# A change to a kernel

A Trainium2 kernel in Tile. Each change is traced through the code before it is run; then its result is given, and at the end why.

## The inputs

From the reference program:

~~~python
D_MODEL = 1024
BATCH = 1
SEQ = 512
DEPTH = 2
N_MIXERS = 2
N_A_LAYERS = (DEPTH + 1) // 2
N_B_LAYERS = DEPTH // 2
DIL_CONFIGS = ((128, 1), (512, 4), (2048, 16))
N_GROUPS = len(DIL_CONFIGS)
A_HEADS = 8
A_HEAD_DIM = 128
A_WIDTH = A_HEADS * A_HEAD_DIM
A_QKV_COLS = 3 * N_GROUPS * A_WIDTH
B_HEADS = 8
Q_LORA = 256
KV_LORA = 128
NOPE_DIM = 128
ROPE_DIM = 64
V_DIM = 128
QK_DIM = NOPE_DIM + ROPE_DIM
B_IN_COLS = Q_LORA + KV_LORA + ROPE_DIM
D_FF = 4 * D_MODEL
ROPE_THETA = 10000.0
EPS = 1e-6
Q_BLOCK = 128
NEG_FILL = -1e30
kernel_name = "hybrid_dilated_mla_encoder"
_drawn_inputs = setup_inputs
def setup_inputs(seed: int = 0) -> dict:
    key = jax.random.key(seed)
    ks = jax.random.split(key, 16)
    def w(k, shape, fan_in):
        return jax.random.normal(k, shape, jnp.float32) * (fan_in ** -0.5)
    def gain(k, shape):
        return 1.0 + 0.05 * jax.random.normal(k, shape, jnp.float32)
    return {
        "x": jax.random.normal(ks[0], (BATCH, SEQ, D_MODEL), jnp.float32),
        "norm_mix": gain(ks[1], (DEPTH, D_MODEL)),
        "norm_ffn": gain(ks[2], (DEPTH, D_MODEL)),
        "a_w_qkv": w(ks[3], (N_A_LAYERS, D_MODEL, A_QKV_COLS), D_MODEL),
        "a_q_gain": gain(ks[4], (N_A_LAYERS, N_GROUPS, A_HEAD_DIM)),
        "a_k_gain": gain(ks[5], (N_A_LAYERS, N_GROUPS, A_HEAD_DIM)),
        "a_w_o": w(ks[6], (N_A_LAYERS, A_WIDTH, D_MODEL), A_WIDTH),
        "b_w_in": w(ks[7], (N_B_LAYERS, D_MODEL, B_IN_COLS), D_MODEL),
        "b_q_a_gain": gain(ks[8], (N_B_LAYERS, Q_LORA)),
        "b_w_qb": w(ks[9], (N_B_LAYERS, Q_LORA, B_HEADS * QK_DIM), Q_LORA),
        "b_kv_a_gain": gain(ks[10], (N_B_LAYERS, KV_LORA)),
        "b_w_kvb": w(ks[11], (N_B_LAYERS, KV_LORA, B_HEADS * (NOPE_DIM + V_DIM)), KV_LORA),
        "b_q_gain": gain(ks[12], (N_B_LAYERS, QK_DIM)),
        "b_k_gain": gain(ks[13], (N_B_LAYERS, QK_DIM)),
        "b_w_o": w(ks[14], (N_B_LAYERS, B_HEADS * V_DIM, D_MODEL), B_HEADS * V_DIM),
        "ffn_w1": w(jax.random.fold_in(ks[15], 0), (DEPTH, D_MODEL, D_FF), D_MODEL),
        "ffn_w2": w(jax.random.fold_in(ks[15], 1), (DEPTH, D_FF, D_MODEL), D_FF),
    }
def setup_inputs(seed=0):
    import zlib
    import numpy as np
    out = dict(_drawn_inputs(seed))
    spreads = {}
    factors = {'norm_mix': 3.711,
     'a_q_gain': 8.0,
     'a_k_gain': 8.0,
     'b_q_a_gain': 8.0,
     'b_kv_a_gain': 4.39,
     'b_q_gain': 8.0,
     'b_k_gain': 8.0}
    for name, (base, spread) in spreads.items():
        noise = np.random.default_rng([zlib.crc32(name.encode()), seed]).standard_normal(out[name].shape)
        drawn = base * np.exp(spread * noise) if base else spread * noise
        out[name] = __import__('jax').numpy.asarray(drawn.astype(out[name].dtype))
    for name, factor in factors.items():
        out[name] = (out[name] * factor).astype(out[name].dtype)
    return out
~~~

## The kernel

This version passes the check below. Parts that the changes do not touch are left out, as marked.

~~~python
import math
from contextlib import ExitStack
import numpy as np
import concourse.bass as bass
import concourse.tile as tile
from concourse import mybir
from concourse._compat import with_exitstack
F32 = mybir.dt.float32
F32R = mybir.dt.float32r
AF = mybir.ActivationFunctionType
ALU = mybir.AluOpType
AX = mybir.AxisListType
PSUM = bass.MemoryType.PSUM
P = 128
S = 512
NT = S // P
D = 1024
KD = D // P
NG = 3
HA = 8
HB = 8
DH = 128
QL, KVL, RD = 256, 128, 64
QKD = DH + RD
# ... lines 25 to 29 left out
SCALE_B = 1.0 / math.sqrt(QKD)
# ... lines 31 to 35 left out
C_COSA = C_SINB + NT * 32
C_SINA = C_COSA + NT * 64
# ... lines 38 to 45 left out
C_KEEP = C_COSA
# ... lines 47 to 70 left out
def encoder_kernel(ctx: ExitStack, tc: tile.TileContext, x, norm_mix, norm_ffn, a_w_qkv, a_q_gain, a_k_gain,
                   a_w_o, b_w_in, b_q_a_gain, b_w_qb, b_kv_a_gain, b_w_kvb, b_q_gain, b_k_gain, b_w_o,
                   ffn_w1, ffn_w2, consts, out):
    nc = tc.nc
    V, A, G, PE = nc.vector, nc.scalar, nc.gpsimd, nc.tensor
    uid = [0]
    def nm(s):
        uid[0] += 1
        return f"{s}_{uid[0]}"
    x_v = x[0].rearrange("(m r) d -> m r d", r=NT)
    out_v = out[0].rearrange("(m r) d -> m r d", r=NT)
    cpool = ctx.enter_context(tc.tile_pool(name="cpool", bufs=1))
    big = ctx.enter_context(tc.tile_pool(name="big", bufs=1))
    wp = ctx.enter_context(tc.tile_pool(name="wp", bufs=4))
    gp = ctx.enter_context(tc.tile_pool(name="gp", bufs=1))
    st = ctx.enter_context(tc.tile_pool(name="st", bufs=6))
    acc_p = ctx.enter_context(tc.tile_pool(name="acc_p", bufs=4, space=PSUM))
# ... lines 88 to 94 stand in the diff
    def transpose(o, i):
        PE.transpose(o, i, ident)
    def rstd_of(ss, n, dim, name):
        v = st.tile([P, 8], F32, tag="rs_v", name=nm("rs_v"))
        G.tensor_scalar(v[:, :n], ss, 1.0 / dim, EPS, op0=ALU.mult, op1=ALU.add)
# ... lines 100 to 118 stand in the diff
        kt0 = 0
        for gi, g in enumerate(groups):
# ... lines 121 to 143 stand in the diff
            return [(ah, hi[:, :n], sl), (ah, lo[:, :n], sl), (al, hi[:, :n], sl)]
        return mm
# ... lines 146 to 154 stand in the diff
        for half in range(2):
            tp = tp_p.tile([P, 512], F32, tag="tp", name=nm("tp"))
            for j in range(4):
                transpose(tp[:, j * P:(j + 1) * P], xn[:, (half * 4 + j) * P:(half * 4 + j + 1) * P])
            hi = hT[:, half * 4:half * 4 + 4, 0, r * P:(r + 1) * P]
            lo = hT[:, half * 4:half * 4 + 4, 1, r * P:(r + 1) * P]
            tv = tp.rearrange("p (k t) -> p k t", k=4)
            A.activation(hi, tv, AF.Copy)
            V.tensor_tensor(lo, tv, hi.bitcast(F32), op=ALU.subtract)
    def gain_table(src, n, name):
        t = gp.tile([P, D], F32, tag="gain", name=nm(name))
        nc.sync.dma_start(t[:, :n], src.partition_broadcast(P))
        return t
    def new_hT():
# ... lines 169 to 182 stand in the diff
            tc.tile_pool(name="adram", bufs=2, space=bass.MemoryType.DRAM) as ad:
        ca = ap_.tile([P, C_ALL - C_KEEP], F32, name="ca")
        nc.sync.dma_start(ca, consts[:, C_KEEP:C_ALL])
        def cc(a, b):
            return ca[:, a - C_KEEP:b - C_KEEP]
        cosA = cc(C_COSA, C_SINA).rearrange("p (r d) -> p r d", r=NT)
        sinA = cc(C_SINA, C_M1).rearrange("p (r d) -> p r d", r=NT)
        m1, m2 = cc(C_M1, C_M2), cc(C_M2, C_M0)
        m0 = cc(C_M0, C_SEL).rearrange("p (i k) -> p i k", i=NT)
        sel, r4, sel2, i4 = cc(C_SEL, C_R4), cc(C_R4, C_SEL2), cc(C_SEL2, C_I4), cc(C_I4, C_ALL)
# ... lines 193 to 210 stand in the diff
                a4 = acc.rearrange("p (c d) -> p c d", c=4)
                a5 = acc.rearrange("p (t h d) -> p t h d", t=2, h=2)
                ss = st.tile([P, 8], F32, tag="qss", name=nm("qss"))
                junk = aw.tile([P, P], F32, tag="junk", name=nm("junk"), bufs=1)
                for c in range(4):
                    A.activation(junk, a4[:, c], AF.Square, accum_out=ss[:, c:c + 1])
                t1 = aw.tile([P, 4, DH], F32, tag="t1", name=nm("t1"))
                t2 = aw.tile([P, 4, DH], F32, tag="t2", name=nm("t2"))
                t15 = t1.rearrange("p (t h) d -> p t h d", t=2)
                t25 = t2.rearrange("p (t h) d -> p t h d", t=2)
                V.tensor_tensor(t15, a5, cosg[g][:, r].unsqueeze(2).broadcast_to([P, 2, 2, DH]), op=ALU.mult)
                for hf in range(2):
                    o_ = 64 - hf * 64
                    V.tensor_tensor(t25[:, :, :, hf * 64:hf * 64 + 64], a5[:, :, :, o_:o_ + 64],
                                    sing[g][:, r, :, o_:o_ + 64].unsqueeze(2).broadcast_to([P, 2, 2, 64]),
                                    op=ALU.mult)
                rs = rstd_of(ss[:, 0:4], 4, DH, "qrs")
                G.tensor_tensor(t1, t1, t2, op=ALU.add)
                G.tensor_tensor(t1, t1, rs.unsqueeze(2).broadcast_to([P, 4, DH]), op=ALU.mult)
                tp = tp_p.tile([P, 512], F32, tag="tp", name=nm("tp"))
                for c in range(4):
                    transpose(tp[:, c * P:(c + 1) * P], t1[:, c])
                tv = tp.rearrange("p (c t) -> p c t", c=4)
                if g == 0:
                    dst = qkT.rearrange("p c (m r) -> p c m r", r=NT)[:, :, :, r]
# ... lines 236 to 243 stand in the diff
                for part in range(2 if g == 0 else 1):
                    sc = sc_p.tile([P, 512], F32, tag="sc", name=nm("sc"))
                    pt = Pt[g][h]
                    if g == 0:
                        for ii in range(2):
                            i = 2 * part + ii
                            q_i = qT[:, i * P:(i + 1) * P]
                            PE.matmul(sc[:, ii * 256:ii * 256 + 128], lhsT=q_i, rhs=kT[:, i * P:(i + 1) * P],
                                      start=True, stop=True)
                            base, step = SEG_A[i], SEG_B[i] - SEG_A[i]
                            for s_, off in ((0, SEG_A[i]), (1, SEG_B[i])):
                                PE.matmul(sc[:, ii * 256 + 128 + 64 * s_:ii * 256 + 192 + 64 * s_], lhsT=q_i,
                                          rhs=kT[:, off:off + 64], start=True, stop=True)
                        sv = sc.rearrange("p (i k) -> p i k", i=2)
                        pv = pt[:, 2 * part:2 * part + 2, :]
                        V.tensor_tensor(pv, sv, m0[:, 2 * part:2 * part + 2, :], op=ALU.add)
# ... lines 260 to 276 left out
            vt = aw.tile([P, NT, NG, DH], F32, tag="vt", name=nm("vt"))
            def evac(r, acc):
                A.activation(vt[:, r], acc[:, :384].rearrange("p (g d) -> p g d", g=NG), AF.Copy)
# ... lines 280 to 289 left out
            ps = sc_p.tile([P, 512], F32, tag="sc", name=nm("scm"))
# ... lines 291 to 295 left out
            mx = st.tile([P, 2, NT], F32, tag="mx", name=nm("mx"), bufs=2)
# ... lines 297 to 315 left out
            ps2 = sc_p.tile([P, 512], F32, tag="sc", name=nm("scm"))
# ... lines 317 to 324 left out
        def pv(b, h, Pt, vt, v0n, v0c):
            pts = []
            for g in (1, 2):
                tp = tp_p.tile([P, 512], F32, tag="tp", name=nm("tp"))
                for r in range(NT):
                    transpose(tp[:, r * P:(r + 1) * P], Pt[g][h][:, r])
                pT = aw.tile([P, 512], F32, tag="pT", name=nm("pT"), bufs=4)
                V.tensor_copy(pT, tp)
                pts.append(pT)
            for part in range(2):
                tp = tp_p.tile([P, 512], F32, tag="tp", name=nm("tp"))
                for i in range(NT):
                    transpose(tp[:, i * P:(i + 1) * P], Pt[0][h][:, i, part * P:(part + 1) * P])
                pT = aw.tile([P, 512], F32, tag="pT", name=nm("pT"), bufs=4)
                A.activation(pT.rearrange("p (i r j) -> p i r j", i=NT, r=NT),
                             tp.rearrange("p (i j r) -> p i r j", i=NT, r=NT), AF.Copy)
                pts.append(pT)
            o = sc_p.tile([P, 512], F32, tag="sc", name=nm("sco"))
            ov = o.rearrange("p (r m) -> p r m", r=NT)
            for r in range(NT):
                for g in (1, 2):
                    PE.matmul(o[:, r * P:(r + 1) * P], lhsT=vt[:, r, g], rhs=pts[g - 1][:, r * P:(r + 1) * P],
                              start=(r == 0 and g == 1), stop=False, skip_group_check=True)
            for i in range(NT):
                for part, vv in ((0, v0n), (1, v0c)):
                    PE.matmul(ov[:, :, 32 * i:32 * i + 32], lhsT=vv[:, i, h], rhs=pts[2 + part][:, i * P:(i + 1) * P],
                              start=False, stop=(i == NT - 1 and part == 1), skip_group_check=True)
            V.tensor_copy(oT[:, 2 * b + h], o)
        for b in range(HA // 2):
# ... lines 354 to 361 stand in the diff
            v0c = ap_.tile([P, NT, 2, DH], F32, tag="v0c", name=nm("v0c"))
            nc.sync.dma_start(v0n, vd.rearrange("(i p) (h d) -> p i h d", p=P, h=2))
# ... lines 364 to 369 stand in the diff
    def project(oT_hl, w, resid, gain_src, hT_n, pool, g_name):
        gain = gain_table(gain_src, D, g_name)
        for c in range(2):
            def evac(r, acc, c=c):
                sl = resid[:, r, 512 * c:512 * c + 512]
                V.tensor_tensor(sl, sl, acc, op=ALU.add)
                if c == 1:
                    norm_tile(r, resid[:, r], gain, hT_n, pool)
            run_block(w_units(w, 512 * c, 512), [1, 1, 1, 1] if c == 0 else [4], 512, act_stationary(oT_hl, 512), evac)
    def mlp(w1, w2, hT_m, resid, pool, done):
        for half in range(2):
            a2 = pool.tile([P, 16, 2, S], F32R, tag="a2", name=nm("a2"))
# ... lines 382 to 401 stand in the diff
                    V.tensor_tensor(sl, sl, acc, op=ALU.add)
                    if half == 1 and c == 1:
                        done(r)
# ... lines 405 to 419 stand in the diff
        def done0(r):
# ... lines 421 to 435 stand in the diff
            gn = bp.tile([P, 2], F32, name="gn")
            for t, src in enumerate((b_q_gain, b_k_gain)):
                nc.sync.dma_start(gr[:, t], src[0, DH:QKD].partition_broadcast(P))
                nc.sync.dma_start(gn[:, t:t + 1], src[0, 0:DH].unsqueeze(1))
            cgB = bp.tile([P, NT, 2, RD], F32, name="cgB")
            sgB = bp.tile([P, NT, 2, RD], F32, name="sgB")
            for t in range(2):
                for hf in range(2):
                    gb = gr[:, t, hf * 32:hf * 32 + 32].unsqueeze(1).broadcast_to([P, NT, 32])
                    G.tensor_tensor(cgB[:, :, t, hf * 32:hf * 32 + 32], cosB, gb, op=ALU.mult)
                    G.tensor_tensor(sgB[:, :, t, hf * 32:hf * 32 + 32], sinB, gb, op=ALU.mult)
            G.tensor_scalar(sgB[:, :, :, 32:64], sgB[:, :, :, 32:64], -1.0, None, op0=ALU.mult)
            cT = bp.tile([P, 3, 2, S], F32R, name="cT")
            krr = bp.tile([P, NT, RD], F32, name="krr")
            ssr = bp.tile([P, NT], F32, name="ssr")
            def evac_lat(r, acc):
                junk = bw.tile([P, QL], F32, tag="junkb", name=nm("junkb"), bufs=1)
                ss = st.tile([P, 8], F32, tag="lss", name=nm("lss"))
# ... lines 454 to 458 left out
                G.tensor_scalar(v[:, 1:2], ss[:, 1:2], 1.0 / KVL, EPS, op0=ALU.mult, op1=ALU.add)
                rs = st.tile([P, 8], F32, tag="lrs", name=nm("lrs"))
                G.tensor_tensor(rs[:, 0:2], v[:, 0:2], nhalf[:, 0:2], op=ALU.pow)
                cn = bw.tile([P, QL + KVL], F32, tag="cn", name=nm("cn"))
                V.scalar_tensor_tensor(cn[:, 0:QL], acc[:, 0:QL], rs[:, 0:1], gl[:, 0:QL], op0=ALU.mult, op1=ALU.mult)
                V.scalar_tensor_tensor(cn[:, QL:384], acc[:, QL:384], rs[:, 1:2], gl[:, QL:384], op0=ALU.mult,
                                       op1=ALU.mult)
                t2 = bw.tile([P, RD], F32, tag="kr2", name=nm("kr2"))
                V.tensor_tensor(krr[:, r], acc[:, 384:448], cgB[:, r, 1], op=ALU.mult)
                V.tensor_tensor(t2[:, 0:32], acc[:, 416:448], sgB[:, r, 1, 32:64], op=ALU.mult)
                V.tensor_tensor(t2[:, 32:64], acc[:, 384:416], sgB[:, r, 1, 0:32], op=ALU.mult)
                G.tensor_tensor(krr[:, r], krr[:, r], t2, op=ALU.add)
                tp = tp_p.tile([P, 512], F32, tag="tp", name=nm("tp"))
                for j in range(3):
                    transpose(tp[:, j * P:(j + 1) * P], cn[:, j * P:(j + 1) * P])
                tv = tp[:, :384].rearrange("p (k t) -> p k t", k=3)
# ... lines 475 to 578 stand in the diff
        with tc.tile_pool(name="bn", bufs=1, reuse_waits="tile") as bn:
            project(oB, b_w_o[0], resid, norm_ffn[1:2, :].rearrange("o d -> (o d)"), hT, bn, "g_ffn1")
    with tc.tile_pool(name="mlp1", bufs=1, reuse_waits="tile") as mp:
        mlp(ffn_w1[1], ffn_w2[1], hT, resid, mp, lambda r: nc.sync.dma_start(out_v[:, r, :], resid[:, r]))
_INS = ['x', 'norm_mix', 'norm_ffn', 'a_w_qkv', 'a_q_gain', 'a_k_gain', 'a_w_o', 'b_w_in', 'b_q_a_gain', 'b_w_qb',
        'b_kv_a_gain', 'b_w_kvb', 'b_q_gain', 'b_k_gain', 'b_w_o', 'ffn_w1', 'ffn_w2']
_OUTS = [((1, 512, 1024), 'float32')]
def kernel(**inputs):
    import numpy as _np
    import concourse.bacc as _bacc
    import concourse.tile as _tile
    from concourse import mybir as _mybir
    from concourse.bass_utils import run_bass_kernel_spmd as _run
    nc = _bacc.Bacc("TRN2", target_bir_lowering=False, num_devices=1)
    arrays, args = {}, []
    for name in _INS:
        a = _np.ascontiguousarray(inputs[name])
        arrays[f"in_{name}_dram"] = a
        args.append(nc.dram_tensor(f"in_{name}_dram", a.shape, _mybir.dt.from_np(a.dtype), kind="ExternalInput").ap())
    c = shape_constants()
    arrays["in_consts_dram"] = c
    args.append(nc.dram_tensor("in_consts_dram", c.shape, _mybir.dt.from_np(c.dtype), kind="ExternalInput").ap())
# ... lines 601 to 607 stand in the diff
    return got[0]
~~~

## The check

Each version is built for the chip and then run in the instruction-level simulator with its race detector on. The run must end, and the outputs must be finite and agree with the reference within bounds. A version can fail by a data race, a semaphore race, a deadlock, NaN or inf, wrong values, a read of memory that it has not written, or a refusal by the build. The simulator fills memory that was never written with NaN and refuses most reads of bytes that still belong to an earlier tile. Tile gives a tile its slot at its first write; tiles of one tag take their slots in the order in which the code first writes them, while other ready work may be reordered; a deadlock over slots is found when the kernel is built.

## Change 1, to the kernel above

~~~diff
--- before.py
+++ after.py
@@ -88,7 +88,6 @@
     tp_p = ctx.enter_context(tc.tile_pool(name="tp_p", bufs=2, space=PSUM))
     sc_p = ctx.enter_context(tc.tile_pool(name="sc_p", bufs=2, space=PSUM))
     ck = cpool.tile([P, C_KEEP], F32, name="ck")
-    nc.sync.dma_start(ck, consts[:, 0:C_KEEP])
     ident = ck[:, C_ID:C_ID + P]
     nhalf = cpool.tile([P, 8], F32, name="nhalf")
     V.memset(nhalf, -0.5)
@@ -100,19 +99,25 @@
         r = st.tile([P, 8], F32, tag=name, name=nm(name))
         G.tensor_tensor(r[:, :n], v[:, :n], nhalf[:, :n], op=ALU.pow)
         return r[:, :n]
-    def load_unit(src, nk, dims, n):
+    early = {}
+    def load_raw(src, nk, dims, n):
         raw = wp.tile([P, 2, 512], F32, tag="raw", name=nm("raw"), bufs=3)
-        hi = wp.tile([P, 2, 512], F32R, tag="whi", name=nm("whi"))
-        lo = wp.tile([P, 2, 512], F32R, tag="wlo", name=nm("wlo"))
         dst = raw[:, :nk, :n]
         if dims:
             dst = dst.rearrange("p k (t c) -> p k t c", t=dims)
-        for k in range(nk):
-            nc.sync.dma_start(dst[:, k], src[:, k])
+            for k in range(nk):
+                nc.sync.dma_start(dst[:, k], src[:, k])
+        else:
+            nc.sync.dma_start(dst, src)
+        return raw
+    def load_unit(src, nk, dims, n, key=None):
+        raw = early.pop(key) if key in early else load_raw(src, nk, dims, n)
+        hi = wp.tile([P, 2, 512], F32R, tag="whi", name=nm("whi"))
+        lo = wp.tile([P, 2, 512], F32R, tag="wlo", name=nm("wlo"))
         A.activation(hi[:, :nk, :n], raw[:, :nk, :n], AF.Copy)
         V.tensor_tensor(lo[:, :nk, :n], raw[:, :nk, :n], hi[:, :nk, :n].bitcast(F32), op=ALU.subtract)
         return hi, lo, nk
-    def run_block(units, groups, n, mm, evac, outs=NT):
+    def run_block(units, groups, n, mm, evac, outs=NT, name=None, halves=1):
         accs = [acc_p.tile([P, 512], F32, tag="acc", name=nm("acc")) for _ in range(outs)]
         total = sum(u[1] for u in units)
         ui = 0
@@ -121,23 +126,24 @@
             loaded = []
             for _ in range(g):
                 src, nk, dims = units[ui]
-                loaded.append(load_unit(src, nk, dims, n))
+                loaded.append(load_unit(src, nk, dims, n, (name, ui)))
                 ui += 1
             nkt = 0
-            for o in range(outs):
-                kt = kt0
-                for hi, lo, nk in loaded:
-                    for j in range(nk):
-                        for p_i, (lt, rt, oc) in enumerate(mm(o, kt, hi[:, j], lo[:, j])):
-                            PE.matmul(accs[o][:, oc], lhsT=lt, rhs=rt, start=(kt == 0 and p_i == 0),
-                                      stop=(kt == total - 1 and p_i % 3 == 2))
-                        kt += 1
-                nkt = kt
-                if gi == len(groups) - 1:
-                    evac(o, accs[o])
+            for hv in range(halves):
+                for o in range(outs):
+                    kt = kt0
+                    for hi, lo, nk in loaded:
+                        for j in range(nk):
+                            for p_i, (lt, rt, oc) in enumerate(mm(o, kt, hi[:, j], lo[:, j], hv)):
+                                PE.matmul(accs[o][:, oc], lhsT=lt, rhs=rt, start=(kt == 0 and p_i == 0 and hv == 0),
+                                          stop=(kt == total - 1 and p_i == 2), skip_group_check=halves > 1)
+                            kt += 1
+                    nkt = kt
+                    if gi == len(groups) - 1 and hv == halves - 1:
+                        evac(o, accs[o])
             kt0 = nkt
     def act_stationary(hT, n):
-        def mm(r, kt, hi, lo):
+        def mm(r, kt, hi, lo, hv):
             ah = hT[:, kt, 0, r * P:(r + 1) * P]
             al = hT[:, kt, 1, r * P:(r + 1) * P]
             sl = slice(0, n)
@@ -146,9 +152,9 @@
     def w_units(w, n0, n):
         v = w.rearrange("(k p) c -> p k c", p=P)
         return [(v[:, k:k + 2, n0:n0 + n], 2, None) for k in range(0, v.shape[1], 2)]
-    def norm_tile(r, src, gain_b, hT, pool):
+    def norm_tile(r, src, gain_b, hT, pool, xn_bufs=2):
         ss = st.tile([P, 8], F32, tag="nss", name=nm("nss"))
-        xn = pool.tile([P, D], F32, tag="xn", name=nm("xn"), bufs=2)
+        xn = pool.tile([P, D], F32, tag="xn", name=nm("xn"), bufs=xn_bufs)
         A.activation(xn, src, AF.Square, accum_out=ss[:, 0:1])
         rs = rstd_of(ss[:, 0:1], 1, D, "nrs")
         V.scalar_tensor_tensor(xn, src, rs, gain_b, op0=ALU.mult, op1=ALU.mult)
@@ -169,14 +175,28 @@
         return big.tile([P, KD, 2, S], F32R, tag="hT", name=nm("hT"))
     hT = new_hT()
     x16 = ctx.enter_context(tc.tile_pool(name="x16", bufs=1))
-    gain_b = gain_table(norm_mix[0:1, :].rearrange("o d -> (o d)"), D, "g_mix0")
-    with tc.tile_pool(name="n0", bufs=1, reuse_waits="tile") as n0:
-        for r in range(NT):
-            xt = n0.tile([P, D], F32, tag="xt", name=nm("xt"), bufs=4)
-            nc.sync.dma_start(xt, x_v[:, r, :])
-            norm_tile(r, xt, gain_b, hT, n0)
     w6 = a_w_qkv[0].rearrange("(k p) (t g h d) -> p k t g (h d)", p=P, t=3, g=NG, h=HA)
     w7 = a_w_qkv[0].rearrange("(k p) (t g h d) -> p k t g h d", p=P, t=3, g=NG, h=HA)
+    def qk_units(b, g):
+        return [(w6[:, k:k + 2, 0:2, g, 256 * b:256 * b + 256], 2, 2) for k in range(0, KD, 2)]
+    with tc.tile_pool(name="n0", bufs=1, reuse_waits="tile") as n0:
+        xts = [n0.tile([P, D], F32, tag="xt", name=nm("xt"), bufs=4) for r in range(NT)]
+        def load_x(r):
+            for hf in range(2):
+                nc.sync.dma_start(xts[r][:, 512 * hf:512 * hf + 512], x_v[:, r, 512 * hf:512 * hf + 512])
+        def load_w0(k):
+            early[("first", k)] = load_raw(*qk_units(0, 0)[k], 512)
+        load_x(0)
+        nc.sync.dma_start(ck, consts[:, 0:C_KEEP])
+        gain_b = gain_table(norm_mix[0:1, :].rearrange("o d -> (o d)"), D, "g_mix0")
+        load_w0(0)
+        load_x(1)
+        load_w0(1)
+        load_x(2)
+        load_x(3)
+        load_w0(2)
+        for r in range(NT):
+            norm_tile(r, xts[r], gain_b, hT, n0)
     oT = x16.tile([P, HA, S], F32, tag="x16", name="oT")
     with tc.tile_pool(name="apool", bufs=1, reuse_waits="tile") as ap_, \
             tc.tile_pool(name="aw", bufs=2, reuse_waits="tile") as aw, \
@@ -193,18 +213,17 @@
         gqk = ap_.tile([P, 2, NG * DH], F32, name="gqk")
         for t, src in enumerate((a_q_gain, a_k_gain)):
             nc.sync.dma_start(gqk[:, t, :], src[0].rearrange("g d -> (g d)").partition_broadcast(P))
-        cosg, sing = [], []
-        for g in range(NG):
+        cosg, sing = {}, {}
+        def tables(g):
             cg = ap_.tile([P, NT, 2, DH], F32, name=f"cosg{g}")
             sg = ap_.tile([P, NT, 2, DH], F32, name=f"sing{g}")
             for t in range(2):
                 for hf in range(2):
                     gb = gqk[:, t, g * DH + hf * 64:g * DH + hf * 64 + 64].unsqueeze(1).broadcast_to([P, NT, 64])
-                    G.tensor_tensor(cg[:, :, t, hf * 64:hf * 64 + 64], cosA, gb, op=ALU.mult)
-                    G.tensor_tensor(sg[:, :, t, hf * 64:hf * 64 + 64], sinA, gb, op=ALU.mult)
-            G.tensor_scalar(sg[:, :, :, 64:128], sg[:, :, :, 64:128], -1.0, None, op0=ALU.mult)
-            cosg.append(cg)
-            sing.append(sg)
+                    V.tensor_tensor(cg[:, :, t, hf * 64:hf * 64 + 64], cosA, gb, op=ALU.mult)
+                    V.scalar_tensor_tensor(sg[:, :, t, hf * 64:hf * 64 + 64], sinA, -1.0 if hf else 1.0, gb,
+                                           op0=ALU.mult, op1=ALU.mult)
+            cosg[g], sing[g] = cg, sg
         def qk_block(b, g, Pt, stats, first):
             qkT = aw.tile([P, 4, S], F32, tag="qkT", name=nm("qkT"))
             def evac(r, acc):
@@ -236,8 +255,8 @@
                 else:
                     dst = qkT[:, :, r * P:(r + 1) * P]
                 A.activation(dst, tv, AF.Copy)
-            units = [(w6[:, k:k + 2, 0:2, g, 256 * b:256 * b + 256], 2, 2) for k in range(0, KD, 2)]
-            run_block(units, [4] if first else [1] * 4, 512, act_stationary(hT, 512), evac)
+            run_block(qk_units(b, g), [4] if first else [1] * 4, 512, act_stationary(hT, 512), evac,
+                      name="first" if first else None)
             m, den, nb = stats
             for h in range(2):
                 qT, kT = qkT[:, h], qkT[:, 2 + h]
@@ -354,8 +373,14 @@
             Pt = [[ap_.tile([P, NT, 256 if g == 0 else P], F32, tag=f"P{g}{h}", name=nm("P")) for h in range(2)]
                   for g in range(NG)]
             stats = [st.tile([P, NG, 2, NT], F32, tag=f"stat{j}", name=nm("stat"), bufs=2) for j in range(3)]
-            for g in range(NG):
-                qk_block(b, g, Pt, stats, b == 0 and g == 0)
+            def qk_all():
+                for g in range(NG):
+                    if b == 0:
+                        tables(g)
+                    qk_block(b, g, Pt, stats, b == 0 and g == 0)
+            last = b == HA // 2 - 1
+            if not last:
+                qk_all()
             vd = ad.tile([S, 2 * DH], F32, tag="vd", name=nm("vd"))
             vts = [v_block(b, h, vd) for h in range(2)]
             v0n = ap_.tile([P, NT, 2, DH], F32, tag="v0n", name=nm("v0n"))
@@ -364,6 +389,9 @@
             for i in range(NT):
                 for s_, off in ((0, SEG_A[i]), (1, SEG_B[i])):
                     nc.sync.dma_start(v0c[64 * s_:64 * s_ + 64, i], vd[off:off + 64, :].rearrange("p (h d) -> p h d", h=2))
+            if last:
+                qk_all()
+                oA = new_hT()
             merge(stats, Pt)
             for h in range(2):
                 pv(b, h, Pt, vts[h], v0n, v0c)
@@ -382,20 +410,19 @@
             for grp in range(4):
                 c0 = (half * 4 + grp) * 512
                 first = half == 0 and grp == 0
-                def mm(o, kt, hi, lo, split=first):
+                def mm(o, kt, hi, lo, hv, n=256 if first else 512):
                     wh, wl = hi[:, o * P:(o + 1) * P], lo[:, o * P:(o + 1) * P]
-                    sl = slice(0, 512)
-                    hh, hl = hT_m[:, kt, 0, :], hT_m[:, kt, 1, :]
+                    sl = slice(hv * n, hv * n + n)
+                    hh, hl = hT_m[:, kt, 0, sl], hT_m[:, kt, 1, sl]
                     return [(wh, hh, sl), (wh, hl, sl), (wl, hh, sl)]
                 def evac(o, acc, grp=grp):
                     f = grp * 4 + o
-                    rl = pool.tile([P, S], F32, tag="rl", name=nm("rl"), bufs=3)
+                    rl = pool.tile([P, S], F32, tag="rl", name=nm("rl"), bufs=2)
                     A.activation(rl, acc, AF.Relu)
                     A.activation(a2[:, f, 0], rl, AF.Square)
-                    sq = pool.tile([P, S], F32, tag="sq", name=nm("sq"), bufs=2)
-                    V.tensor_tensor(sq, rl, rl, op=ALU.mult)
-                    V.tensor_tensor(a2[:, f, 1], sq, a2[:, f, 0].bitcast(F32), op=ALU.subtract)
-                run_block(w_units(w1, c0, 512), [1] * 4, 512, mm, evac)
+                    V.tensor_tensor(rl, rl, rl, op=ALU.mult)
+                    V.tensor_tensor(a2[:, f, 1], rl, a2[:, f, 0].bitcast(F32), op=ALU.subtract)
+                run_block(w_units(w1, c0, 512), [4] if first else [1] * 4, 512, mm, evac, halves=2 if first else 1)
             for c in range(2):
                 def evac(r, acc, c=c):
                     sl = resid[:, r, 512 * c:512 * c + 512]
@@ -405,15 +432,16 @@
                 run_block(w_units(w2[2048 * half:2048 * half + 2048, :], 512 * c, 512),
                           [1] * 4 + [4] if half == 1 and c == 1 else [1] * 8, 512, act_stationary(a2, 512), evac)
     resid = None
+    h1p = tc.tile_pool(name="h1p", bufs=1, reuse_waits="tile")
+    h1 = h1p.__enter__()
+    hT = h1.tile([P, KD, 2, S], F32R, name="hT_f0")
     with tc.tile_pool(name="mo", bufs=1, reuse_waits="tile") as mo:
-        oA = mo.tile([P, HA, 2, S], F32R, name="oA")
         for h in range(HA):
             A.activation(oA[:, h, 0], oT[:, h], AF.Copy)
             V.tensor_tensor(oA[:, h, 1], oT[:, h], oA[:, h, 0].bitcast(F32), op=ALU.subtract)
         resid = x16.tile([P, NT, D], F32, tag="x16", name="resid")
         for r in range(NT):
             nc.sync.dma_start(resid[:, r], x_v[:, r, :])
-        hT = new_hT()
         project(oA, a_w_o[0], resid, norm_ffn[0:1, :].rearrange("o d -> (o d)"), hT, mo, "g_ffn0")
     with tc.tile_pool(name="mlp0", bufs=1, reuse_waits="tile") as mp:
         state = {}
@@ -421,15 +449,16 @@
             if r == 0:
                 state["g"] = gain_table(norm_mix[1:2, :].rearrange("o d -> (o d)"), D, "g_mix1")
                 state["hT"] = new_hT()
-            norm_tile(r, resid[:, r], state["g"], state["hT"], mp)
+            norm_tile(r, resid[:, r], state["g"], state["hT"], mp, xn_bufs=1)
         mlp(ffn_w1[0], ffn_w2[0], hT, resid, mp, done0)
+    h1p.__exit__(None, None, None)
     hT = state["hT"]
     if True:
         with tc.tile_pool(name="bpool", bufs=1, reuse_waits="tile") as bp, \
                 tc.tile_pool(name="bw", bufs=2, reuse_waits="tile") as bw:
             cosB = ck[:, C_COSB:C_SINB].rearrange("p (r d) -> p r d", r=NT)
             sinB = ck[:, C_SINB:C_COSA].rearrange("p (r d) -> p r d", r=NT)
-            gl = bp.tile([P, QL + KVL], F32, name="gl")
+            gl = gp.tile([P, D], F32, tag="gain", name="gl")
             nc.sync.dma_start(gl[:, 0:QL], b_q_a_gain[0].partition_broadcast(P))
             nc.sync.dma_start(gl[:, QL:QL + KVL], b_kv_a_gain[0].partition_broadcast(P))
             gr = bp.tile([P, 2, RD], F32, name="gr")
@@ -475,104 +504,162 @@
                 hi, lo = cT[:, :, 0, r * P:(r + 1) * P], cT[:, :, 1, r * P:(r + 1) * P]
                 A.activation(hi, tv, AF.Copy)
                 V.tensor_tensor(lo, tv, hi.bitcast(F32), op=ALU.subtract)
-            run_block(w_units(b_w_in[0], 0, 448), [4], 448, act_stationary(hT, 448), evac_lat)
-            oB = new_hT()
-            for b in range(HB // 2):
-                qn = bw.tile([P, 2, 2, S], F32R, tag="qn", name=nm("qn"))
-                kn = bw.tile([P, 2, 2, S], F32R, tag="kn", name=nm("kn"))
-                qr = bw.tile([P, 2, S], F32R, tag="qr", name=nm("qr"))
-                kr = bw.tile([P, 2, 2, S], F32R, tag="kr", name=nm("kr"))
-                vt = bw.tile([P, NT, 2, DH], F32, tag="vb", name=nm("vb"))
-                rq = bw.tile([P, NT, 2], F32, tag="rqs", name=nm("rqs"))
-                def evac_q(r, acc):
-                    a3 = acc[:, :384].rearrange("p (h d) -> p h d", h=2)
-                    junk = bw.tile([P, QL], F32, tag="junkb", name=nm("junkb"), bufs=1)
-                    ss = st.tile([P, 8], F32, tag="qss", name=nm("qss"))
-                    for h in range(2):
-                        A.activation(junk[:, 0:QKD], a3[:, h], AF.Square, accum_out=ss[:, h:h + 1])
-                    rs = rstd_of(ss[:, 0:2], 2, QKD, "qrs")
-                    G.tensor_scalar(rq[:, r], rs, SCALE_B, None, op0=ALU.mult)
-                    qs = bw.tile([P, 2, DH], F32, tag="qs", name=nm("qs"), bufs=1)
-                    A.activation(qs, a3[:, :, 0:DH], AF.Copy)
-                    rt = bw.tile([P, 2, RD], F32, tag="rt", name=nm("rt"), bufs=1)
-                    r2 = bw.tile([P, 2, RD], F32, tag="r2", name=nm("r2"), bufs=1)
-                    V.tensor_tensor(rt, a3[:, :, DH:QKD], cgB[:, r, 0].unsqueeze(1).broadcast_to([P, 2, RD]), op=ALU.mult)
-                    for hf in range(2):
-                        o_ = 32 - 32 * hf
-                        V.tensor_tensor(r2[:, :, hf * 32:hf * 32 + 32], a3[:, :, DH + o_:DH + o_ + 32],
-                                        sgB[:, r, 0, o_:o_ + 32].unsqueeze(1).broadcast_to([P, 2, 32]), op=ALU.mult)
-                    rd = bw.tile([P, 2, 2, RD], F32, tag="rd", name=nm("rd"), bufs=1)
-                    G.tensor_tensor(rd[:, :, 0], rt, r2, op=ALU.add)
-                    G.tensor_copy(rd[:, :, 1], rd[:, :, 0])
+            wq = b_w_qb[0].rearrange("(k p) c -> p k c", p=P)
+            wkv = b_w_kvb[0].rearrange("(k p) c -> p k c", p=P)
+            def new_pair(p):
+                d = {"p": p}
+                d["qn"], d["qr"] = [None] * NT, [None] * NT
+                d["kn"] = bw.tile([P, 2, 2, S], F32R, tag="kn", name=nm("kn"), bufs=2)
+                d["kr"] = bw.tile([P, 2, 2, S], F32R, tag="kr", name=nm("kr"), bufs=2)
+                d["v"] = bw.tile([P, NT, 2, DH], F32, tag="vb", name=nm("vb"), bufs=2)
+                d["rq"] = bw.tile([P, NT, 2], F32, tag="rqs", name=nm("rqs"), bufs=2)
+                d["wq"] = load_unit(wq[:, :, 384 * p:384 * p + 384], 2, None, 384)
+                d["wkv"] = load_unit(wkv[:, :, 512 * p:512 * p + 512], 1, None, 512)
+                return d
+            def proj(d, which, r, k0, n):
+                hi, lo, nk = d[which]
+                acc = acc_p.tile([P, 512], F32, tag="acc", name=nm("acc"))
+                sl = slice(r * P, (r + 1) * P)
+                for j in range(nk):
+                    for i, (c, w) in enumerate(((0, hi), (0, lo), (1, hi))):
+                        PE.matmul(acc[:, :n], lhsT=cT[:, k0 + j, c, sl], rhs=w[:, j, :n], start=(j == 0 and i == 0),
+                                  stop=(j == nk - 1 and i == 2))
+                return acc
+            def q_chunk(d, r):
+                acc = proj(d, "wq", r, 0, 384)
+                a3 = acc[:, :384].rearrange("p (h d) -> p h d", h=2)
+                junk = bw.tile([P, QL], F32, tag="junkb", name=nm("junkb"), bufs=1)
+                ss = st.tile([P, 8], F32, tag="qss", name=nm("qss"))
+                for h in range(2):
+                    A.activation(junk[:, 0:QKD], a3[:, h], AF.Square, accum_out=ss[:, h:h + 1])
+                rs = rstd_of(ss[:, 0:2], 2, QKD, "qrs")
+                G.tensor_scalar(d["rq"][:, r], rs, SCALE_B, None, op0=ALU.mult)
+                qs = bw.tile([P, 2, DH], F32, tag="qs", name=nm("qs"), bufs=2)
+                A.activation(qs, a3[:, :, 0:DH], AF.Copy)
+                rt = bw.tile([P, 2, RD], F32, tag="rt", name=nm("rt"))
+                r2 = bw.tile([P, 2, RD], F32, tag="r2", name=nm("r2"))
+                V.tensor_tensor(rt, a3[:, :, DH:QKD], cgB[:, r, 0].unsqueeze(1).broadcast_to([P, 2, RD]), op=ALU.mult)
+                for hf in range(2):
+                    o_ = 32 - 32 * hf
+                    V.tensor_tensor(r2[:, :, hf * 32:hf * 32 + 32], a3[:, :, DH + o_:DH + o_ + 32],
+                                    sgB[:, r, 0, o_:o_ + 32].unsqueeze(1).broadcast_to([P, 2, 32]), op=ALU.mult)
+                rd = bw.tile([P, 2, 2, RD], F32, tag="rd", name=nm("rd"), bufs=2)
+                G.tensor_tensor(rd[:, :, 0], rt, r2, op=ALU.add)
+                G.tensor_copy(rd[:, :, 1], rd[:, :, 0])
+                def part2():
                     tp = tp_p.tile([P, 512], F32, tag="tp", name=nm("tp"))
                     for h in range(2):
                         transpose(tp[:, h * P:(h + 1) * P], qs[:, h])
                         transpose(tp[:, (2 + h) * P:(3 + h) * P], rd[:, h].rearrange("p c d -> p (c d)"))
                     tv = tp.rearrange("p (c t) -> p c t", c=4)
-                    sl = slice(r * P, (r + 1) * P)
-                    A.activation(qn[:, :, 0, sl], tv[:, 0:2], AF.Copy, scale=gn[:, 0:1])
-                    V.scalar_tensor_tensor(qn[:, :, 1, sl], tv[:, 0:2], gn[:, 0:1], qn[:, :, 0, sl].bitcast(F32),
+                    qn = bw.tile([P, 2, 2, P], F32R, tag=f"qn{r}", name=nm("qn"), bufs=1)
+                    qr = bw.tile([P, 2, P], F32R, tag=f"qr{r}", name=nm("qr"), bufs=1)
+                    d["qn"][r], d["qr"][r] = qn, qr
+                    A.activation(qn[:, :, 0], tv[:, 0:2], AF.Copy, scale=gn[:, 0:1])
+                    V.scalar_tensor_tensor(qn[:, :, 1], tv[:, 0:2], gn[:, 0:1], qn[:, :, 0].bitcast(F32),
                                            op0=ALU.mult, op1=ALU.subtract)
-                    A.activation(qr[:, :, sl], tv[:, 2:4], AF.Copy)
-                    V.tensor_tensor(qr[64:128, :, sl], tv[64:128, 2:4], qr[64:128, :, sl].bitcast(F32), op=ALU.subtract)
-                def evac_kv(r, acc):
-                    a4 = acc.rearrange("p (h c d) -> p h c d", h=2, c=2)
-                    junk = bw.tile([P, QL], F32, tag="junkb", name=nm("junkb"), bufs=1)
-                    ss = st.tile([P, 8], F32, tag="kss", name=nm("kss"))
-                    for h in range(2):
-                        A.activation(junk[:, 0:DH], a4[:, h, 0], AF.Square, accum_out=ss[:, h:h + 1])
-                    G.tensor_tensor(ss[:, 0:2], ss[:, 0:2], ssr[:, r:r + 1].broadcast_to([P, 2]), op=ALU.add)
-                    rs = rstd_of(ss[:, 0:2], 2, QKD, "krs")
-                    A.activation(vt[:, r], a4[:, :, 1], AF.Copy)
-                    ks = bw.tile([P, 2, DH], F32, tag="ks", name=nm("ks"), bufs=1)
-                    V.tensor_tensor(ks, a4[:, :, 0], rs.unsqueeze(2).broadcast_to([P, 2, DH]), op=ALU.mult)
-                    kd = bw.tile([P, 2, 2, RD], F32, tag="kd", name=nm("kd"), bufs=1)
-                    for h in range(2):
-                        G.tensor_scalar(kd[:, h], krr[:, r].unsqueeze(1).broadcast_to([P, 2, RD]), rs[:, h:h + 1], None,
-                                        op0=ALU.mult)
+                    A.activation(qr, tv[:, 2:4], AF.Copy)
+                    V.tensor_tensor(qr[64:128], tv[64:128, 2:4], qr[64:128].bitcast(F32), op=ALU.subtract)
+                return part2
+            def kv_chunk(d, r):
+                acc = proj(d, "wkv", r, 2, 512)
+                a4 = acc.rearrange("p (h c d) -> p h c d", h=2, c=2)
+                junk = bw.tile([P, QL], F32, tag="junkb", name=nm("junkb"), bufs=1)
+                ss = st.tile([P, 8], F32, tag="kss", name=nm("kss"))
+                for h in range(2):
+                    A.activation(junk[:, 0:DH], a4[:, h, 0], AF.Square, accum_out=ss[:, h:h + 1])
+                G.tensor_tensor(ss[:, 0:2], ss[:, 0:2], ssr[:, r:r + 1].broadcast_to([P, 2]), op=ALU.add)
+                rs = rstd_of(ss[:, 0:2], 2, QKD, "krs")
+                A.activation(d["v"][:, r], a4[:, :, 1], AF.Copy)
+                ks = bw.tile([P, 2, DH], F32, tag="ks", name=nm("ks"), bufs=2)
+                V.tensor_tensor(ks, a4[:, :, 0], rs.unsqueeze(2).broadcast_to([P, 2, DH]), op=ALU.mult)
+                kd = bw.tile([P, 2, 2, RD], F32, tag="kd", name=nm("kd"), bufs=2)
+                for h in range(2):
+                    G.tensor_scalar(kd[:, h], krr[:, r].unsqueeze(1).broadcast_to([P, 2, RD]), rs[:, h:h + 1], None,
+                                    op0=ALU.mult)
+                def part2():
                     tp = tp_p.tile([P, 512], F32, tag="tp", name=nm("tp"))
                     for h in range(2):
                         transpose(tp[:, h * P:(h + 1) * P], ks[:, h])
                         transpose(tp[:, (2 + h) * P:(3 + h) * P], kd[:, h].rearrange("p c d -> p (c d)"))
                     tv = tp.rearrange("p (c t) -> p c t", c=4)
                     sl = slice(r * P, (r + 1) * P)
+                    kn, kr = d["kn"], d["kr"]
                     A.activation(kn[:, :, 0, sl], tv[:, 0:2], AF.Copy, scale=gn[:, 1:2])
                     V.scalar_tensor_tensor(kn[:, :, 1, sl], tv[:, 0:2], gn[:, 1:2], kn[:, :, 0, sl].bitcast(F32),
                                            op0=ALU.mult, op1=ALU.subtract)
                     A.activation(kr[:, :, 0, sl], tv[:, 2:4], AF.Copy)
                     V.tensor_tensor(kr[:, :, 1, sl], tv[:, 2:4], kr[:, :, 0, sl].bitcast(F32), op=ALU.subtract)
-                wq = b_w_qb[0].rearrange("(k p) c -> p k c", p=P)
-                wkv = b_w_kvb[0].rearrange("(k p) c -> p k c", p=P)
-                cq, ckv = cT[:, 0:2], cT[:, 2:3]
-                run_block([(wq[:, :, 384 * b:384 * b + 384], 2, None)], [1], 384, act_stationary(cq, 384), evac_q)
-                run_block([(wkv[:, :, 512 * b:512 * b + 512], 1, None)], [1], 512, act_stationary(ckv, 512), evac_kv)
-                for h in range(2):
-                    pT = [bw.tile([P, S], F32, tag=f"pT{j}", name=nm("pT"), bufs=1) for j in range(NT)]
-                    for r in range(NT):
-                        sl = slice(r * P, (r + 1) * P)
-                        sc = sc_p.tile([P, 512], F32, tag="sc", name=nm("sc"))
-                        ops = [(qn[:, h, 0, sl], kn[:, h, 0]), (qn[:, h, 0, sl], kn[:, h, 1]),
-                               (qn[:, h, 1, sl], kn[:, h, 0]), (qr[:, h, sl], kr[:, h, 0]), (qr[:, h, sl], kr[:, h, 1])]
-                        for i, (lt, rt) in enumerate(ops):
-                            PE.matmul(sc, lhsT=lt, rhs=rt, start=(i == 0), stop=(i == 4))
-                        mx = st.tile([P, 4], F32, tag="bmx", name=nm("bmx"))
-                        V.tensor_reduce(mx[:, 0:1], sc, axis=AX.X, op=ALU.max)
-                        V.tensor_scalar(mx[:, 1:2], mx[:, 0:1], rq[:, r, h:h + 1], -1.0, op0=ALU.mult, op1=ALU.mult)
-                        pe = bw.tile([P, S], F32, tag="pe", name=nm("pe"), bufs=3)
-                        A.activation(pe, sc, AF.Exp, bias=mx[:, 1:2], scale=rq[:, r, h:h + 1], accum_out=mx[:, 2:3])
-                        V.reciprocal(mx[:, 3:4], mx[:, 2:3])
-                        G.tensor_scalar(pe, pe, mx[:, 3:4], None, op0=ALU.mult)
-                        tp = tp_p.tile([P, 512], F32, tag="tp", name=nm("tp"))
-                        for j in range(NT):
-                            transpose(tp[:, j * P:(j + 1) * P], pe[:, j * P:(j + 1) * P])
-                        for j in range(NT):
-                            eng = V.tensor_copy if j % 2 else A.copy
-                            eng(pT[j][:, sl], tp[:, j * P:(j + 1) * P])
-                    o = sc_p.tile([P, 512], F32, tag="sc", name=nm("sco"))
+                return part2
+            def score(d, h, r):
+                qn, qr, kn, kr = d["qn"][r], d["qr"][r], d["kn"], d["kr"]
+                rq = d["rq"][:, r, h:h + 1]
+                sc = sc_p.tile([P, 512], F32, tag="sc", name=nm("sc"))
+                ops = [(qn[:, h, 0], kn[:, h, 0]), (qn[:, h, 0], kn[:, h, 1]), (qn[:, h, 1], kn[:, h, 0]),
+                       (qr[:, h], kr[:, h, 0]), (qr[:, h], kr[:, h, 1])]
+                for i, (lt, rt) in enumerate(ops):
+                    PE.matmul(sc, lhsT=lt, rhs=rt, start=(i == 0), stop=(i == 4))
+                mx = st.tile([P, 4], F32, tag="bmx", name=nm("bmx"))
+                V.tensor_reduce(mx[:, 0:1], sc, axis=AX.X, op=ALU.max)
+                V.tensor_scalar(mx[:, 1:2], mx[:, 0:1], rq, -1.0, op0=ALU.mult, op1=ALU.mult)
+                pe = bw.tile([P, S], F32, tag="pe", name=nm("pe"), bufs=3)
+                A.activation(pe, sc, AF.Exp, bias=mx[:, 1:2], scale=rq, accum_out=mx[:, 2:3])
+                V.reciprocal(mx[:, 3:4], mx[:, 2:3])
+                G.tensor_scalar(pe, pe, mx[:, 3:4], None, op0=ALU.mult)
+                def part2(pT):
+                    tp = tp_p.tile([P, 512], F32, tag="tp", name=nm("tp"))
                     for j in range(NT):
-                        PE.matmul(o, lhsT=vt[:, j, h], rhs=pT[j], start=(j == 0), stop=(j == NT - 1))
-                    A.activation(oB[:, 2 * b + h, 0], o, AF.Copy)
-                    V.tensor_tensor(oB[:, 2 * b + h, 1], o, oB[:, 2 * b + h, 0].bitcast(F32), op=ALU.subtract)
+                        transpose(tp[:, j * P:(j + 1) * P], pe[:, j * P:(j + 1) * P])
+                    tv = tp.rearrange("p (j t) -> p j t", j=NT)
+                    dst = pT[:, :, r * P:(r + 1) * P]
+                    if r % 2:
+                        A.activation(dst, tv, AF.Copy)
+                    else:
+                        V.tensor_copy(dst, tv)
+                return part2
+            def pv_b(d, h, pT):
+                o = acc_p.tile([P, 512], F32, tag="acc", name=nm("acco"))
+                for j in range(NT):
+                    PE.matmul(o, lhsT=d["v"][:, j, h], rhs=pT[:, j], start=(j == 0), stop=(j == NT - 1))
+                hh = 2 * d["p"] + h
+                A.activation(oB[:, hh, 0], o, AF.Copy)
+                V.tensor_tensor(oB[:, hh, 1], o, oB[:, hh, 0].bitcast(F32), op=ALU.subtract)
+            run_block(w_units(b_w_in[0], 0, 448), [4], 448, act_stationary(hT, 448), evac_lat)
+            oB = new_hT()
+            cur = new_pair(0)
+            late = []
+            for r in range(NT):
+                late += [kv_chunk(cur, r), q_chunk(cur, r)]
+                if r:
+                    late.pop(0)()
+                    late.pop(0)()
+            for f in late:
+                f()
+            pend, tail, nxt, pT = [], [], None, None
+            plan = {1: [(kv_chunk, 0)], 2: [(kv_chunk, 1)], 3: [(kv_chunk, 2)], 4: [(kv_chunk, 3), (q_chunk, 0)],
+                    5: [(q_chunk, 1)], 6: [(q_chunk, 2)], 7: [(q_chunk, 3)]}
+            for s_ in range(HB * NT + 2):
+                p, c = divmod(s_, 8)
+                if s_ < HB * NT:
+                    if c == 0 and p:
+                        cur = nxt
+                    pend.append((cur, c // 4, c % 4, score(cur, c // 4, c % 4)))
+                if s_ >= 2:
+                    d, h2, r2, f = pend.pop(0)
+                    if r2 == 0:
+                        pT = bw.tile([P, NT, S], F32, tag="pT", name=nm("pT"))
+                    f(pT)
+                    if r2 == 3:
+                        pv_b(d, h2, pT)
+                if p + 1 < HB // 2:
+                    if c == 1:
+                        nxt = new_pair(p + 1)
+                    fresh = [fn(nxt, r) for fn, r in plan.get(c, [])]
+                    if c == 7:
+                        tail, fresh = tail + fresh, []
+                    for f in tail:
+                        f()
+                    tail = fresh
     bh = ctx.enter_context(tc.tile_pool(name="bh", bufs=1, reuse_waits="tile"))
     hT = bh.tile([P, KD, 2, S], F32R, name="hT_f1")
     if True:
@@ -601,7 +688,7 @@
     for i, (shape, dtype) in enumerate(_OUTS):
         dt = _mybir.dt.from_np(_np.dtype(dtype))
         args.append(nc.dram_tensor(f"out_{i}_dram", shape, dt, kind="ExternalOutput").ap())
-    with _tile.TileContext(nc) as tc:
+    with _tile.TileContext(nc, schedule_with_timeline_sim=True) as tc:
         encoder_kernel(tc, *args)
     r = _run(nc, [arrays], core_ids=[0])
     got = tuple(r.results[0][f"out_{i}_dram"] for i in range(len(_OUTS)))
~~~

### Trace

1. Hunks in order.
- a. `ck` load moves below `load_x(0)`.
- b. `load_raw` split from `load_unit`; `early` dict; tag `raw` (3 slots); one DMA for units without `dims`.
- c. `run_block` gains `name` and `halves`; new `start`/`stop` on `acc` (4 PSUM slots).
- d. `norm_tile` gains `xn_bufs`.
- e. Prologue: four `xt`, three early `raw` tiles.
- f. `cosg`/`sing` built per g on VectorE.
- g. Last b: `v_block` before `qk_all`; `oA = new_hT()` in tag `hT` (`big`, 1 slot).
- h. mlp: first block `[4]` with two halves; `rl` in place, 2 slots; `sq` removed.
- i. Pool `h1p` holds `hT_f0`; `gl` moves to tag `gain` (1 slot).
- j. Layer B pipelined: tags `qn{r}`, `qr{r}` (1 slot), `kn`, `kr`, `vb`, `rqs`, `pT` (2 slots), `whi`/`wlo` (4 slots), `acc`.
- k. `schedule_with_timeline_sim=True`.

2. Hunks a, b, e. Is `ident` read before `ck` is written? The DMA is traced before the `norm_tile` loop, so the transposes depend on it. The three early `raw` tiles fill all 3 slots. Block "first" pops keys 0, 1, 2 and casts each into `whi`/`wlo`; unit 3 needs a `raw` slot, freed by the cast of unit 0, which waits on nothing later. Other blocks look up `(None, ui)`, never in `early`. The merged DMA has source `[p, 2, n]` and destination `raw[:, :nk, :n]`, partitions in dim 0, F32 to F32.

3. Hunks c, h: do two groups collide in one bank? hv=0: each `accs[o]` gets `start` at kt=0, p_i=0, columns 0:256. The Trainium skill, page "PSUM — Partial Sum Buffer", says that this flag clears the written-bits of the whole 2 KiB bank, and that a matmul without it overwrites where the bit is clear. hv=1, kt=0 writes columns 256:512 with `start=False`: bits clear, so it overwrites, then kt=1..7 accumulate. No second `start` touches the bank. `groups=[4]` keeps all 8 k-tiles in one pass, in the 4 `whi` slots. `evac` runs only at hv=1. `rl` in place: the Square read precedes `V.tensor_tensor(rl, rl, rl)` on the same tile, with full overlap of operands.

4. Hunk f. `sinA * (-1 or 1) * gb` equals the old product and negation. Both SBUF inputs start at partition 0. `tables(g)` runs at b=0, which is not `last` (b=3), before `qk_block` reads `cosg[g]`.

5. Hunk g. At b=3 the order is `v_block` twice, `v0n`/`v0c` loads, `qk_all`, `merge`, `pv`. Both `vt` tiles fit the 2 slots of `aw`. `oA` is first written in pool `mo`, after every reader of the first `hT` (the b=3 matmuls) has been traced. `stats` and `Pt` are first written in `qk_all`. The bodies of `v_block` and `merge` are mostly left out.

6. Hunk i: slot chains. Tag `hT`: first `hT`, `oA` (last read in `project`), `state["hT"]` (written in `done0`), `oB` (written after the `w_in` block). Each writer follows the last reader of its predecessor. Tag `gain`: `g_mix0`, `g_ffn0`, `g_mix1`, `gl`, `g_ffn1`. `gl` waits on the `done0` norms; its readers take only columns 0:384, both parts written by DMA. `h1p` is entered before `mo` and left after `mp`, so pools nest.

7. Space, bytes per partition. Permanent: `big` 32768, `wp` 11×4096 = 45056, `gp` 4096, `x16` 16384, total 98304. `ck`: 128 + 2×128 columns or so, its constants partly left out, about 1536; `st` is a few KiB at most. mlp0: `h1p` 32768 + `a2` 65536 + `rl` 4096 + `xn` 4096 = 106496. Sum 204800 + 1536 + 32 = 206368 against about 208 KiB (the Trainium skill, page "SBUF — State Buffer"); about 6,400 bytes remain for `st`, estimated at about 2800. Layer B: `kn`, `kr`, `pT` 16384 each, `vb` 8192, `qn` 8192, `qr` 4096, `pe` 6144, `qs`, `rd`, `ks`, `kd` 8192, `rt`, `r2` 2048, `cn` 3072, `junkb` 1024, `kr2` 512, `rqs` 64: 90688. `bp`: 12288 + 4096 + 1024 + 512 + 64 = 17984. With 98304 this is 206976, plus 1568 and about 2800 gives 211344, some 1500 bytes under. The exact `st` and `ck` sizes are left out, so the margin is an estimate.

8. Hunk j, loop by hand. Prologue: `late` holds kv0, q0, kv1, q1 before the first pops, so at most two `ks`/`kd` and two `qs`/`rd` are live: 2 slots suffice.
- s=0,1: score(h0, r0), score(h0, r1). s=1: `new_pair(1)` takes `whi` slots 3 and 4; kv0 part 1.
- s=2..4: each step issues the new part 1, then the previous part 2. At c=4: kv3 and q0 part 1, kv2 part 2.
- c=5: kv3 and q0 part 2. `qn0` of the next pair needs the single slot; the last reader, score(h1, r0), was traced at c=4.
- c=6: q1 part 2 after score(h1, r1) at c=5. c=7: `tail + fresh` runs q2 then q3 part 2; score(h1, r3) was traced at the head of that step.
- s=8: `cur = nxt`; all four `qn`, `kn`, `kr` columns are written.
- s=9: pop gives (pair 0, h1, r3), `pv_b` reads `d["v"]`, then `new_pair(2)`; its `vb` is first written after that read.
- s=24..31: p=3, no plan. s=32, 33: p=4, no score; the last two pops finish head 7.
Pops total 32, matching 32 scores, so `oB[:, 0..7]` is complete.

9. Slots in flight. `pe`: scores s-2, s-1, s are live, 3 slots. `pT` is created at r2=0, filled over r=0..3 as `[key, j, query]`, read by `pv_b` at r2=3, the old `pT[j][:, sl]` layout. `sc` is freed by Exp, `acc` by its own evacuation. No tile waits on an instruction traced after its first write.

10. Engines and values. New GpSimd instructions touch SBUF only. `qr[64:128]` with `tv[64:128]` has one PSUM and one SBUF input on the same quadrants. `proj` reproduces hi·hi, hi·lo, lo·hi with `k0` 0 and 2; `wkv` has nk=1. `whi` and `wlo` are read only in `[:, :nk, :n]`.

11. Weighing. No certain fault was found. The riskiest new access is the hv=1 write into columns 256:512 without `start`, closed by `start=(kt == 0 and p_i == 0 and hv == 0)` clearing the bank once. Next is `qn{r}` reuse, closed by the c=5..7 placement. The open risk is a build refusal for SBUF space in layer B, estimated to fit. The forecast is a pass.

Verdict before the run: it passes the check (chance of passing: 70 in 100).

### Result

The version passed the check.

## Why change 1 passed

A near version deadlocked:

~~~text
DeadlockException: Deadlock detected!
Tile whi_1796_9693 (needed by I-9695, InstActivation from kernel.py::117) is waiting for a slot of tag 'whi' of pool 'wp' (bufs=4); all of that tag's slots are held by whi_1504_8607, whi_1507_8613, whi_1630_9051, whi_1633_9057.
Tile raw_1804_9781 (needed by I-9782, InstDMACopy from kernel.py::111) is waiting for a slot of tag 'raw' of pool 'wp' (bufs=3); all of that tag's slots are held by raw_1795_9691, raw_1798_9721, raw_1801_9751.
Tile vb_1501_8603 (needed by I-8643, InstActivation from kernel.py::573) is waiting for a slot of tag 'vb' of pool 'bw' (bufs=2); all of that tag's slots are held by vb_1288_7902, vb_1378_8178.
[cut]
~~~

From that version to this one:

~~~diff
--- before.py
+++ after.py
@@ -636,20 +636,13 @@
             for f in late:
                 f()
-            pend, tail, nxt = [], [], None
+            pend, tail, nxt, pT = [], [], None, None
+            plan = {1: [(kv_chunk, 0)], 2: [(kv_chunk, 1)], 3: [(kv_chunk, 2)], 4: [(kv_chunk, 3), (q_chunk, 0)],
+                    5: [(q_chunk, 1)], 6: [(q_chunk, 2)], 7: [(q_chunk, 3)]}
             for s_ in range(HB * NT + 2):
-                p, h, r = s_ // 8, s_ // 4 % 2, s_ % 4
+                p, c = divmod(s_, 8)
                 if s_ < HB * NT:
-                    if h == 0 and r == 0 and p:
+                    if c == 0 and p:
                         cur = nxt
-                    if h == 0 and r == 0 and p + 1 < HB // 2:
-                        nxt = new_pair(p + 1)
-                    pend.append((cur, h, r, score(cur, h, r)))
-                    if p + 1 < HB // 2:
-                        tail.append((kv_chunk, q_chunk)[h](nxt, r))
-                if len(tail) > 1 or (tail and r == 3 and h == 1):
-                    tail.pop(0)()
-                    if r == 3 and h == 1:
-                        while tail:
-                            tail.pop(0)()
+                    pend.append((cur, c // 4, c % 4, score(cur, c // 4, c % 4)))
                 if s_ >= 2:
                     d, h2, r2, f = pend.pop(0)
@@ -659,4 +652,13 @@
                     if r2 == 3:
                         pv_b(d, h2, pT)
+                if p + 1 < HB // 2:
+                    if c == 1:
+                        nxt = new_pair(p + 1)
+                    fresh = [fn(nxt, r) for fn, r in plan.get(c, [])]
+                    if c == 7:
+                        tail, fresh = tail + fresh, []
+                    for f in tail:
+                        f()
+                    tail = fresh
     bh = ctx.enter_context(tc.tile_pool(name="bh", bufs=1, reuse_waits="tile"))
     hT = bh.tile([P, KD, 2, S], F32R, name="hT_f1")
~~~

The tightest place is tag `vb`, with 2 slots. The rule, from the code and the check's description: a tile's first write needs a free slot, and tiles of one tag are first written in code order. Pair 0 keeps its `vb` until `pv_b` of its second head at s=9. The block `if c == 1: nxt = new_pair(p + 1)`, placed after `pv_b(d, h2, pT)`, puts pair 2's write `A.activation(d["v"][:, r], a4[:, :, 1], AF.Copy)` behind that last read.

The near version has the same write, but runs `new_pair` and `kv_chunk` at `h == 0 and r == 0` (s=8). The message shows vb_1501, pair 2 by the name counter, waiting on vb_1288 and vb_1378. The message is cut and does not name the cycle. Likely: `ks` reads the same `acc` bank from VectorE and is ordered behind the stalled copy; the Trainium skill, page "PSUM — Partial Sum Buffer", says two engines reading one bank collide. The `tp` that needs `ks` at s=9 precedes the `tp` that completes `pT`, so `pv_b` never frees the slot. The `whi` and `raw` waits likely follow, since pair 2's projections never finish. A chip run: not run.

The trace in hindsight. Step 8 decided it: the s=9 line puts `pv_b` before `new_pair(2)`, the order the near version broke. Step 11 ranked the half-bank write and `qn{r}` first and left `vb` out of the ranking. Step 7's sums recount (206368, 90688, 17984, 211344) but rested on guessed sizes for `ck` and `st`; the build settles that the space fits. Step 5 rested on the left-out bodies of `v_block` and `merge`. Step 3 did not mention `skip_group_check=halves > 1`, which by its name skips a group check for the block with two halves. The simulator accepted the written-bit argument; on the chip it is not run.

To carry over. When a change pipelines the next iteration's producers into the current loop, find for each tag with N slots the step of the last read of tile k and check that the first write of tile k+N is traced after it. Include readers that a pending queue delays past the iteration boundary.
